# A change to a kernel

A Trainium2 kernel in Tile. Each change is traced through the code before it is run; then its result is given, and at the end why.

## The inputs

From the reference program:

~~~python
D_MODEL = 1024
BATCH = 1
SEQ = 256
DEPTH = 1
DEC_BATCH = 8
DEC_SEQ = 1
PAST_LEN = 1024
PAGE_SIZE = 128
MIX_WIDTH = D_MODEL
H_RET = 8
D_RET = MIX_WIDTH // (2 * H_RET)
H_ATT = 8
D_HEAD = MIX_WIDTH // (2 * H_ATT)
RET_W = H_RET * D_RET
ATT_W = H_ATT * D_HEAD
H_IDX = 8
D_IDX = 64
TOPK_MAX = 256
N_EXPERTS = 32
TOP_K = 4
D_FF = D_MODEL
SWIGLU_LIMIT = 7.0
SWIGLU_ALPHA = 1.702
ROPE_THETA = 10000.0
EPS = 1e-6
CHUNK = 128
Q_BLOCK = 128
IN_COLS = 4 * RET_W + 3 * ATT_W + H_IDX * D_IDX + D_IDX + H_IDX
kernel_name = 'hymba_retention_dsa_moe_adaln_step'
F32 = jnp.float32
_drawn_inputs = setup_inputs
def setup_inputs(seed: int = 0) -> dict:
    key = jax.random.key(seed)
    ks = jax.random.split(key, 32)
    n_pages = PAST_LEN // PAGE_SIZE
    n_used = DEC_BATCH * n_pages
    n_pool = n_used + n_used // 4
    def nrm(k, shape, scale):
        return jax.random.normal(k, shape, F32) * scale
    page_table = jax.random.permutation(ks[0], n_pool)[:n_used].reshape(DEC_BATCH, n_pages).astype(jnp.int32)
    return {
        'x_prompt': nrm(ks[1], (BATCH, SEQ, D_MODEL), 1.0),
        'x_sample': nrm(ks[2], (DEC_BATCH, DEC_SEQ, D_MODEL), 1.0),
        'cache_k': nrm(ks[3], (DEPTH, n_pool, PAGE_SIZE, H_ATT, D_HEAD), 1.0),
        'cache_v': nrm(ks[4], (DEPTH, n_pool, PAGE_SIZE, H_ATT, D_HEAD), 1.0),
        'cache_idx_k': nrm(ks[5], (DEPTH, n_pool, PAGE_SIZE, D_IDX), 1.0),
        'state_ret': nrm(ks[6], (DEPTH, DEC_BATCH, H_RET, D_RET, D_RET), 1.0),
        'page_table': page_table,
        'c_prompt': nrm(ks[7], (BATCH, D_MODEL), 1.0),
        'c_sample': nrm(ks[8], (DEC_BATCH, D_MODEL), 1.0),
        'ada_w': nrm(ks[9], (DEPTH, D_MODEL, 6 * D_MODEL), 0.5 * D_MODEL ** -0.5),
        'ada_b': nrm(ks[10], (DEPTH, 6 * D_MODEL), 0.02),
        'norm1_w': 1.0 + nrm(ks[11], (DEPTH, D_MODEL), 0.02),
        'w_in': nrm(ks[12], (DEPTH, D_MODEL, IN_COLS), D_MODEL ** -0.5),
        'q_norm_w': 1.0 + nrm(ks[13], (DEPTH, D_HEAD), 0.02),
        'k_norm_w': 1.0 + nrm(ks[14], (DEPTH, D_HEAD), 0.02),
        'idx_k_norm_w': 1.0 + nrm(ks[15], (DEPTH, D_IDX), 0.02),
        'ret_gn_w': 1.0 + nrm(ks[16], (DEPTH, RET_W), 0.02),
        'w_out': nrm(ks[17], (DEPTH, MIX_WIDTH, D_MODEL), MIX_WIDTH ** -0.5),
        'norm2_w': 1.0 + nrm(ks[18], (DEPTH, D_MODEL), 0.02),
        'router_w': nrm(ks[19], (DEPTH, D_MODEL, N_EXPERTS), D_MODEL ** -0.5),
        'router_b': nrm(ks[20], (DEPTH, N_EXPERTS), 0.01),
        'w_gate_up': nrm(ks[21], (DEPTH, N_EXPERTS, D_MODEL, 2 * D_FF), D_MODEL ** -0.5),
        'b_gate_up': nrm(ks[22], (DEPTH, N_EXPERTS, 2 * D_FF), 0.01),
        'w_down': nrm(ks[23], (DEPTH, N_EXPERTS, D_FF, D_MODEL), D_FF ** -0.5),
        'b_down': nrm(ks[24], (DEPTH, N_EXPERTS, D_MODEL), 0.01),
    }
def setup_inputs(seed=0):
    import zlib
    import numpy as np
    out = dict(_drawn_inputs(seed))
    spreads = {}
    factors = {'cache_k': 3.323,
     'cache_idx_k': 2.851,
     'q_norm_w': 8.0,
     'k_norm_w': 8.236,
     'idx_k_norm_w': 2.908,
     'ret_gn_w': 7.647,
     'router_b': 9.304,
     'b_gate_up': 28.694,
     'b_down': 35.625,
     'norm2_w': 3.842}
    for name, (base, spread) in spreads.items():
        noise = np.random.default_rng([zlib.crc32(name.encode()), seed]).standard_normal(out[name].shape)
        drawn = base * np.exp(spread * noise) if base else spread * noise
        out[name] = __import__('jax').numpy.asarray(drawn.astype(out[name].dtype))
    for name, factor in factors.items():
        out[name] = (out[name] * factor).astype(out[name].dtype)
    return out
~~~

## The kernel

This version passes the check below. Parts that the changes do not touch are left out, as marked.

~~~python
import math
from contextlib import ExitStack
import numpy as np
import concourse.bass as bass
import concourse.tile as tile
from concourse import mybir
from concourse._compat import with_exitstack
from concourse.masks import make_identity
F32 = mybir.dt.float32
BF16 = mybir.dt.bfloat16
I32 = mybir.dt.int32
AF = mybir.ActivationFunctionType
# ... lines 13 to 15 left out
D = 1024
# ... lines 17 to 19 left out
NE, CAP = 32, 64
# ... lines 21 to 23 left out
RING, RING2 = 4, 10
SPILL_AT = 15
def _consts():
# ... lines 27 to 37 left out
    cp, sp = rot(np.arange(256))
# ... lines 39 to 80 left out
    def pack(d):
        off, o, parts = {}, 0, []
        for k, v in d.items():
            v = np.asarray(v, f).reshape(128, -1)
            off[k] = (o, v.shape[1])
            o += v.shape[1]
# ... lines 87 to 89 left out
@with_exitstack
def hybrid_step(ctx, tc, A, O, KP, KT, DEC, poff, toff, dbg=None, stop=None):
# ... lines 92 to 109 stand in the diff
        wq[0] += 1
        return v
    ident = per.tile([128, 128], F32, name="ident")
    make_identity(nc, ident)
    epsc = per.tile([128, 1], F32, name="epsc")
    V.memset(epsc, EPS)
    ones_b = per.tile([128, 128], BF16, name="ones_b")
    V.memset(ones_b, 1.0)
    kp = per.tile([128, KP.shape[1]], F32, name="kp")
    def P(n, rows=128):
# ... lines 120 to 142 stand in the diff
        return ps.tile([128, 512], F32, name="tr", bufs=2)
    def smp():
        return ps.tile([128, 512], F32, name="sm", bufs=1)
    def thp():
        return ps.tile([128, 512], F32, name="th", bufs=2)
    def t2():
        return b2.tile([128, 512], F32, name="t2")
    def t1():
        return b1.tile([128, 128], F32, name="t1")
    def t8():
        return b8.tile([128, 2048], F32, name="t8")
    def s1():
        return s1p.tile([128, 128], F32, name="s1")
    def s4t():
        return s4.tile([128, D], F32, name="s4")
    def heads(ap, n):
        return ap.rearrange("p (h d) -> p h d", h=n)
    def transpose(out, in_):
        k = in_.shape[0]
        T.transpose(out, in_, ident[:k, :k])
    cr = b4.tile([32, D], F32, name="t4")
    V.memset(cr, 0.0)
    nc.sync.dma_start(cr[0:1, :], A["c_prompt"])
    nc.sync.dma_start(cr[1:9, :], A["c_sample"])
# ... lines 167 to 173 stand in the diff
    V.tensor_copy(cT, pt[:, :256].rearrange("p (a b) -> p a b", a=8))
    def ada_rows(w, cols):
        t = t2()
        G.memset(t, 0.0)
# ... lines 178 to 180 left out
    def ada_part(b, k0, k1, between=None):
# ... lines 182 to 184 left out
        for k in range(k0, k1):
            w = wtile(A["ada_w"][0, 128 * k:128 * k + 128, 2048 * b:2048 * b + 2048], [128, 2048])
            for j in range(4):
                T.matmul(pa[32 * j:32 * j + 32, :], cT[:, k, :], w[:, 512 * j:512 * j + 512],
                         start=(k == k0), stop=(k == k1 - 1))
            if between is not None:
                between(k)
        V.tensor_add(ada[:, b], pa, bias if k0 == 0 else ada[:, b])
# ... lines 193 to 204 stand in the diff
        V.scalar_tensor_tensor(ada[sl, b], ada[sl, b], 1.0, nw[sl], op0=ALU.add, op1=ALU.mult)
    kt_ = prep.tile([128, KT.shape[1]], F32, name="kt")
    def C(n, rows=128):
# ... lines 208 to 215 stand in the diff
            V.memset(x[0:32, 2, :], 0.0)
            nc.sync.dma_start(x[0:8, 2, :], A["x_sample"].rearrange("b t d -> (b t) d"))
            nc.sync.dma_start(x[:, 0:2, :], A["x_prompt"][0].rearrange("(c p) d -> p c d", p=128))
        if k == 3:
            for g in range(4):
                nc.sync.dma_start(pt32[:, g:g + 1], bass.AP(tensor=ptab.tensor, offset=ptab.offset + 16 * g, ap=[[1, 16], [0, 8], [1, 1]]))
# ... lines 222 to 236 left out
    for q in range(4):
        transpose(pt[:, 128 * q:128 * q + 128], ada[:, 0, 128 * q:128 * q + 128])
    V.tensor_copy(AB, pt.rearrange("p (a b) -> p a b", a=4))
    def rms(src, rows, n, scr):
        ss = prep.tile([128, 2], F32, name="rs", bufs=4)
        S.activation(scr, src, AF.Square, accum_out=ss[:rows, 0:1])
        S.activation(ss[:rows, 1:2], ss[:rows, 0:1], AF.Sqrt, bias=epsc[:rows], scale=1.0 / n)
# ... lines 244 to 250 stand in the diff
        xn = b4.tile([128, D], F32, name="t4")
        r = rms(x[:rows, c], rows, D, xn[:rows])
        V.tensor_scalar(xn[:rows], x[:rows, c], r[:rows], None, op0=ALU.mult)
        xns.append(xn)
    for kk in range(4):
# ... lines 256 to 260 left out
        for u in range(2):
            k = 2 * kk + u
            j, q = divmod(k, 4)
            S.activation(hT[:, k, 0:256], pt[:, 256 * u:256 * u + 256], AF.Identity,
                         bias=AB[:, q, 32 * j:32 * j + 1], scale=AB[:, q, 64 + 32 * j:65 + 32 * j])
    G.memset(hT[:, :, 256:288], 0.0)
    pt = trp()
# ... lines 268 to 288 stand in the diff
    def cached_index_keys(g2):
        o = s8.tile([128, 2048], F32, name="s8").rearrange("p (g q m) -> p g q m", g=2, q=8)
        for gg in range(2):
            t = s4t()
            g = 2 * g2 + gg
            G.indirect_dma_start(out=t, out_offset=None, in_=ikv,
# ... lines 295 to 300 left out
        return o
    ik_first = cached_index_keys(0)
# ... lines 303 to 319 stand in the diff
    def rope(out, z, which, c, n, scr):
        rows = z.shape[0]
# ... lines 322 to 331 left out
        rows = z.shape[0]
# ... lines 333 to 362 left out
        return prep.tile([128, 4, 256], F32, name="qkT", bufs=3)
    def rowst():
        return prep.tile([128, 2, 512], F32, name="rows", bufs=3)
# ... lines 366 to 371 left out
    for c in range(3):
        o = pk[:, 128 * c:128 * c + 72] if c < 2 else smk[0:32, :72]
# ... lines 374 to 383 stand in the diff
        rope(o[:, 0:1], z[:, None, :], "idx_k_norm_w", c, 1, t1)
        return o
    for c in range(2):
        z = t1()
        S.activation(z[:, :72], pk[:, 128 * c:128 * c + 72], AF.Copy)
        V.tensor_scalar(iw[:, c], z[:, 64:72], wsc, None, op0=ALU.mult)
# ... lines 390 to 400 left out
    V.tensor_copy(iks[:, :64], o[:, 0])
    iqT = qkt("iqT")
    for c in range(2):
        z, o = t2(), t2()
        S.activation(z, pq[c], AF.Copy)
        rope(heads(o, 8), heads(z, 8), "one", c, 8, t2)
# ... lines 407 to 416 stand in the diff
        V.tensor_copy(heads(sw, 2)[:, 1], iq_s[:, 0])
        pt = thp()
        transpose(pt[:, 0:128], iq_s.rearrange("p e d -> p (e d)"))
        transpose(pt[:, 128:256], sw)
        for e in range(2):
            for f in range(2):
                src = pt[64 * e:64 * e + 64, 128 * f:128 * f + 128].rearrange("p (j t) -> p t j", j=4)[:, 0:8]
                V.tensor_copy(iqx[64 * e:64 * e + 64, :, (e + f) % 2:8:2], src)
        wx = s1()[:32]
        V.memset(wx, 0.0)
        for j in range(4):
# ... lines 428 to 434 stand in the diff
        for g2 in range(2):
            kt = cached_index_keys(g2) if g2 else ik_first
            rl = s4t()
# ... lines 438 to 444 left out
            for c in range(8):
                T.matmul(pcv[:, c, 4 * g2:4 * g2 + 4], rl[:, 128 * c:128 * c + 128], wsel[:, 4 * g2:4 * g2 + 4],
                         start=True, stop=True)
        pt = thp()
        T.matmul(pt[:, :72], C("repT", 32), iks, start=True, stop=True)
        rep = s1()
# ... lines 451 to 457 stand in the diff
        V.tensor_reduce(s2[:, 1], wj[:, 0:8].rearrange("p (j e) -> p e j", e=2), axis=AX.X, op=ALU.add)
        V.scalar_tensor_tensor(s2[:, 0], s2[:, 0], 0.0, s2[:, 1], op0=ALU.max, op1=ALU.mult)
# ... lines 460 to 506 stand in the diff
        cef = ce.rearrange("p c b -> p (c b)")
        pt = thp()
        T.matmul(pt[:, :144], tri_b, cef, start=True, stop=False)
        for d in range(1, 9):
# ... lines 511 to 535 stand in the diff
        V.tensor_scalar(fm[:, 0], fm[:, 0], -BIG, None, op0=ALU.mult)
        pr_ = thp()
        for b in range(8):
            oh = s4.tile([128, 8, 256], BF16, name="s4")
            for c in range(8):
                V.tensor_scalar(oh[:, c], iota_b, pos[:, c, b:b + 1], None, op0=ALU.is_equal)
            for h in range(2):
# ... lines 543 to 551 stand in the diff
    G.memset(mixT[:, :, 256:288], 0.0)
    def normed(col, w, outp, outs):
        pc, sm = zblock(col)
        tt = qkt(w)
        for c in range(2):
            z, o = t2(), t2()
            S.activation(z, pc[c], AF.Copy)
            head_norm(heads(z, 8), 8, t2)
            rope(heads(o, 8), heads(z, 8), w, c, 8, t2)
            if outp is not None:
                G.dma_start(O[outp][0, 0, 128 * c:128 * c + 128].rearrange("t h d -> t (h d)"), o)
            to_T(tt[:, :, 128 * c:128 * c + 128], o)
# ... lines 564 to 570 stand in the diff
        return tt, o
    def sample_rows(n, o):
        dst = O[n].rearrange("l b t h d -> (l b t) (h d)")
        for j in range(4):
            G.dma_start(dst[:, 128 * j:128 * j + 128], o[32 * j:32 * j + 8, :])
# ... lines 576 to 580 left out
        t = t8() if c else b4.tile([128, D], F32, name="t4")
# ... lines 582 to 592 left out
    for c in range(2):
        nk = 128 * (c + 1)
        rl = big(c)
        def put(hs, pv):
# ... lines 597 to 608 stand in the diff
        V.tensor_add(sc, sc, cau[:, 256 - nk:])
        ams.append(sc)
# ... lines 611 to 615 left out
    av = rowst()
# ... lines 617 to 623 stand in the diff
    rk_pc, rk_sm = zblock(512)
    rkT = qkt("rkT")
    kd = rowst()
    for c in range(2):
        z, o = t2(), t2()
        S.activation(z, rk_pc[c], AF.Copy)
        rope(heads(o, 8), heads(z, 8), "eighth", c, 8, t2)
        to_T(rkT[:, :, 128 * c:128 * c + 128], o)
        G.tensor_mul(heads(kd[:, c], 8), heads(o, 8), C("kdec")[:, :, None].to_broadcast([128, 8, 64]))
    z = t1()
    S.activation(z, rk_sm[:, :128], AF.Copy)
# ... lines 635 to 641 stand in the diff
    ck = A["cache_k"].rearrange("l n p h d -> (l n p) (h d)")
    cv = A["cache_v"].rearrange("l n p h d -> (l n p) (h d)")
    def gather(src, b, h):
        t = kgp.tile([128, 512], F32, name="kg")
# ... lines 646 to 659 stand in the diff
                V.tensor_copy(qx[64 * e:64 * e + 64, j, :, 2 * j + e], qkn[64 * e:64 * e + 64, 0, 32 * j + 4 * g2:32 * j + 4 * g2 + 4])
        pS = thp()
        for h in range(2):
            kts = []
            for b in range(4):
                kg = gather(ck, 4 * g2 + b, h)
# ... lines 666 to 671 left out
            for j in range(4):
                for b in range(4):
                    T.matmul(pS[32 * b:32 * b + 32, 128 * h:128 * h + 128], qx[:, j, b, :],
                             kts[b][:, 128 * j:128 * j + 128], start=(j == 0), stop=(j == 3))
        for j in range(4):
            for b in range(4):
# ... lines 678 to 688 stand in the diff
        V.reciprocal(st[:, 2:3], st[:, 1:2])
        V.tensor_scalar(s, s, st[:, 2:3], None, op0=ALU.mult)
        pn = s1()
        V.tensor_scalar(pn, C("pnm")[:, 128 * g2:128 * g2 + 128], s[:, 256:257], None, op0=ALU.mult)
# ... lines 693 to 696 left out
        pT = s2p.tile([128, 512], F32, name="s2")
# ... lines 698 to 705 left out
        om = s2p.tile([128, 512], F32, name="s2")
# ... lines 707 to 719 left out
    def prompt_scores(c):
        nk = 128 * (c + 1)
        s = big(c)
        def put(hs, pv):
            n = pv.shape[1]
# ... lines 725 to 731 stand in the diff
            S.activation(s[:, h, :nk], s[:, h, :nk], AF.Exp, bias=st[:, 0, h:h + 1], scale=0.125, accum_out=st[:, 1, h:h + 1])
        V.reciprocal(st[:, 2], st[:, 1])
        for h in (0, 4):
            V.tensor_mul(s[:, h:h + 4, :nk], s[:, h:h + 4, :nk], st[:, 2, h:h + 4, None].to_broadcast([128, 4, nk]))
# ... lines 736 to 738 left out
        pT = [b4.tile([128, D], F32, name="t4").rearrange("p (h t) -> p h t", h=8) for _ in range(c + 1)]
# ... lines 740 to 783 left out
    S.dma_start(gnw, bass.AP(tensor=a.tensor, offset=a.offset, ap=[[0, 128], [1, 512]]))
# ... lines 785 to 790 left out
        rows = o.shape[0]
# ... lines 792 to 813 left out
    dec = b4.tile([128, D], F32, name="t4").rearrange("p (h i) -> p h i", h=8)
    S.dma_start(dec, DEC.rearrange("p (h i) -> p h i", h=8))
    for c in range(2):
        inn = b4.tile([128, D], F32, name="t4").rearrange("p (h i) -> p h i", h=8)
# ... lines 818 to 827 left out
        else:
# ... lines 829 to 835 left out
            for e in range(2):
                V.tensor_mul(o4[:, e], pb[e][:, :256].rearrange("p (j v) -> p j v", j=4), qd[:, e, :, None].to_broadcast([128, 4, 64]))
            V.tensor_add(o, o, po)
        group_norm(heads(o, 8), heads(rg[:, c], 8), 8, t2)
# ... lines 840 to 846 stand in the diff
    transpose(pt[:, 0:128], rq_s)
# ... lines 848 to 851 left out
    G.memset(qb, 0.0)
# ... lines 853 to 857 left out
    om = s2p.tile([128, 512], F32, name="s2")
# ... lines 859 to 869 left out
    V.tensor_reduce(qs, heads(qk, 2), axis=AX.X, op=ALU.add)
    o = s1()
    kv = s1()
    V.tensor_mul(heads(o, 2), heads(pm[:, :128], 2), C("g1r")[:, :, None].to_broadcast([128, 2, 64]))
    V.tensor_mul(heads(kv, 2), heads(rv_s, 2), qs[:, :, None].to_broadcast([128, 2, 64]))
    V.tensor_add(o, o, kv)
    V.tensor_mul(rg_s, rg_s, gnw_s)
    group_norm(heads(o, 2), heads(rg_s, 2), 2, s1)
# ... lines 878 to 884 stand in the diff
                 C("selt")[:, :, None].to_broadcast([128, 8, 64]))
    for j in range(4):
        S.activation(st_[:, j], st_[:, j], AF.Copy, scale=C("g1s")[:, j:j + 1])
        pv = thp()
        for e in range(2):
            T.matmul(pv[64 * e:64 * e + 64, :], C("ones")[32 * j:32 * j + 32, 0:64], vx[32 * j:32 * j + 32, 512 * e:512 * e + 512],
# ... lines 891 to 895 left out
    if stop == "mixp":
        nc.sync.dma_start(dbg["mixT"], mixT)
        pre.close()
        psx.close()
        return
# ... lines 901 to 906 stand in the diff
    comb = lat.tile([128, 3, NE], F32, name="comb")
    rankm = lat.tile([128, 2, NE], F32, name="rankm")
    cnt = lat.tile([128, NE], F32, name="cnt")
# ... lines 910 to 932 stand in the diff
        if c < 2:
            for n in range(2):
# ... lines 935 to 941 stand in the diff
            return
        sm = smp()
        for k in range(8):
            for j in range(4):
                T.matmul(sm[32 * j:32 * j + 32, :256], mixT[:, k, 256:288], wot[k // 2][:, k % 2, 256 * j:256 * j + 256], start=(k == 0), stop=(k == 7))
        o4 = b4.tile([128, D], F32, name="t4")
        V.tensor_copy(o4[:, :256], sm[:, :256])
# ... lines 949 to 963 stand in the diff
            for k0 in (0, 4):
# ... lines 965 to 967 left out
                S.activation(h2T[:, k0:k0 + 4, 128 * c:128 * c + 128], pt.rearrange("p (k t) -> p k t", k=4), AF.Copy)
# ... lines 969 to 973 left out
    def router(c):
        rows = 128 if c < 2 else 8
# ... lines 976 to 980 left out
        m8 = prep.tile([128, 8], F32, name="m8", bufs=2)
# ... lines 982 to 1016 left out
    V.tensor_copy(cnt, pr[:, 96:128])
    V.tensor_reduce(cmax, cnt, axis=AX.X, op=ALU.max)
# ... lines 1019 to 1040 stand in the diff
        px = pm_.tile([128, 512], F32, name="px").rearrange("p (k t) -> p k t", k=8)
        for k in range(8):
            for c in range(2):
                T.matmul(px[:, k, 8:64], h2[:, c, 128 * k:128 * k + 128], oh[:, c], start=(c == 0), stop=(c == 1))
# ... lines 1045 to 1065 left out
        V.tensor_scalar(hb[0], hb[0], 7.0, None, op0=ALU.min)
        S.activation(sg, hb[0], AF.Sigmoid, scale=1.702)
        V.tensor_scalar(hb[1], hb[1], 7.0, -7.0, op0=ALU.min, op1=ALU.max)
        V.scalar_tensor_tensor(hb[1], hb[1], 1.0, hb[0], op0=ALU.add, op1=ALU.mult)
        V.tensor_mul(sg, sg, hb[1])
        at = sg.rearrange("p (q j t) -> p q j t", q=4, j=2)
        py = pm_.tile([128, 512], F32, name="py")
# ... lines 1073 to 1079 stand in the diff
            transpose(pt[:, 128 * c:128 * c + 128], og[:, c])
        gT = mp.tile([128, 256], F32, name="gT")
        V.tensor_copy(gT, pt[:, :256])
        if first:
            V.tensor_scalar(accs, ys, gsc, None, op0=ALU.mult)
        elif gsc is not None:
            V.scalar_tensor_tensor(accs, ys, gsc, accs, op0=ALU.mult, op1=ALU.add)
        for c in range(2):
# ... lines 1088 to 1090 left out
            for n in range(2):
                sl = slice(512 * n, 512 * n + 512)
# ... lines 1093 to 1097 left out
    def spill():
        n = CAP - 8
        with tc.If(nc.values_load(cmi[0:1, 0:1], min_val=0, max_val=256) > n):
# ... lines 1101 to 1105 left out
            with tc.For_i(0, -(-256 // n) - 1, 1):
# ... lines 1107 to 1110 left out
                with tc.For_i(0, NE, 1) as ev:
                    left = nc.values_load(ci[0:1, bass.ds(ev, 1)], min_val=0, max_val=256)
                    with tc.If(left > 0):
# ... lines 1114 to 1118 left out
                        gt_ = [wtile(wgu[bass.ds(ev, 1), 128 * k:128 * k + 128, :], [128, 2048]) for k in range(8)]
                        dn_ = [wtile(wdn[bass.ds(ev, 1), 256 * k:256 * k + 256, :].rearrange("o (k p) n -> p (o k) n", p=128), [128, 2, D])
                               for k in range(4)]
# ... lines 1122 to 1129 stand in the diff
            transpose(pt[:32, 128 * c:128 * c + 128], comb[:, c])
        T.matmul(pt[:32, 256:384], comb[:32, 2], P("s64", 32), start=True, stop=True)
        V.tensor_copy(cT2, pt[:32, :384].rearrange("p (c t) -> p c t", c=3))
        for c in range(2):
            for n in range(2):
                sl = slice(512 * n, 512 * n + 512)
                pz = pm_.tile([128, 512], F32, name=f"pz{n}")
                T.matmul(pz, cT2[:, c], bd[:, sl], start=True, stop=True)
                V.tensor_add(accp[:, c, sl], accp[:, c, sl], pz)
        py = pm_.tile([128, 512], F32, name="py")
# ... lines 1140 to 1151 stand in the diff
        expert(lambda k: gt_[k], lambda k: dn_[k // 2][:, k % 2], e,
               lambda b: biasT[:, 8 * b:8 * b + 8, e],
               lambda c: rankm[:, c, e:e + 1], lambda c: comb[:, c, e:e + 1], gs[:, e:e + 1], first=(e == 0))
        if e == 1:
# ... lines 1156 to 1165 stand in the diff
    V.tensor_mul(accs, accs, g2s)
    V.tensor_add(xs2, xs2, accs)
    ys_out = O["y_sample"].rearrange("b t d -> (b t) d")
    for n in range(2):
        nc.sync.dma_start(ys_out[:, 512 * n:512 * n + 512], xs2[64 * n:64 * n + 8])
# ... lines 1171 to 1174 left out
def build(nc, inputs, debug=(), stop=None):
    arrays, A, O = {}, {}, {}
    for n, a in inputs.items():
        a = np.ascontiguousarray(a)
        arrays[f"in_{n}"] = a
        A[n] = nc.dram_tensor(f"in_{n}", a.shape, mybir.dt.from_np(a.dtype), kind="ExternalInput").ap()
# ... lines 1181 to 1185 left out
    for s, n in _OUTS:
        O[n] = nc.dram_tensor(f"out_{n}", s, F32, kind="ExternalOutput").ap()
    dbg = {n: nc.dram_tensor(f"dbg_{n}", s, F32, kind="ExternalOutput").ap() for n, s in debug}
    with tile.TileContext(nc) as tc:
        hybrid_step(tc, A, O, KP, KT, DEC, poff, toff, dbg=dbg, stop=stop)
# ... lines 1191 to 1198 left out
~~~

## The check

Each version is built for the chip and then run in the instruction-level simulator with its race detector on. The run must end, and the outputs must be finite and agree with the reference within bounds. A version can fail by a data race, a semaphore race, a deadlock, NaN or inf, wrong values, a read of memory that it has not written, or a refusal by the build. The simulator fills memory that was never written with NaN and refuses most reads of bytes that still belong to an earlier tile. Tile gives a tile its slot at its first write; tiles of one tag take their slots in the order in which the code first writes them, while other ready work may be reordered; a deadlock over slots is found when the kernel is built.

## Change 1, to the kernel above

~~~diff
--- before.py
+++ after.py
@@ -92,18 +92,20 @@
     nc = tc.nc
     dbg = dbg or {}
     V, S, G, T = nc.vector, nc.scalar, nc.gpsimd, nc.tensor
-    def pool(name, bufs=1, space=None):
+    def pool(name, bufs=1, space=None, side=None):
         kw = {} if space is None else {"space": space}
+        if side is not None:
+            kw["side"] = side
         return tc.tile_pool(name=name, bufs=bufs, reuse_waits="tile", **kw)
     ringp = ctx.enter_context(pool("ring", RING))
     per = ctx.enter_context(pool("per"))
     drp = ctx.enter_context(pool("dram", 1, bass.MemoryType.DRAM))
     rings = [ringp] * RING
     wq = [0]
-    def wtile(src, shape):
+    def wtile(src, shape, rows=128):
         w = rings[wq[0] % len(rings)].tile([128, 2048], F32, name="w")
         n = int(np.prod(shape[1:]))
-        v = w[:, :n]
+        v = w[:rows, :n]
         if len(shape) == 3:
             v = v.rearrange("p (a b) -> p a b", a=shape[1])
         nc.sync.dma_start(v, src)
@@ -120,23 +122,24 @@
         o, w = poff[n]
         return kp[:rows, o:o + w]
     x = per.tile([128, 3, D], F32, name="x")
-    ada = per.tile([128, 3, 512], F32, name="ada")
     mixT = per.tile([128, 8, 288], F32, name="mixT")
     biasT = per.tile([128, 16, NE], F32, name="biasT")
     tri_b = per.tile([128, 128], BF16, name="tri_b")
     psx = ExitStack()
     ps = psx.enter_context(pool("ps", 1, PSUM))
     pre = ExitStack()
+    s8 = pre.enter_context(pool("s8", 1))
+    s4 = pre.enter_context(pool("s4", 2))
+    kgp = pre.enter_context(pool("kgp", 5))
+    pe = pre.enter_context(pool("pe"))
     prep = pre.enter_context(pool("pre"))
     b8 = pre.enter_context(pool("b8", 1))
     b4 = pre.enter_context(pool("b4", 4))
     b2 = pre.enter_context(pool("b2", 5))
     b1 = pre.enter_context(pool("b1", 4))
-    s8 = pre.enter_context(pool("s8", 1))
-    s4 = pre.enter_context(pool("s4", 2))
     s2p = pre.enter_context(pool("s2p", 2))
     s1p = pre.enter_context(pool("s1p", 5))
-    kgp = pre.enter_context(pool("kgp", 5))
+    ada = prep.tile([128, 3, 512], F32, name="ada")
     def acc():
         return ps.tile([128, 512], F32, name="acc", bufs=3)
     def trp():
@@ -167,7 +170,7 @@
     sg = b4.tile([32, D], F32, name="t4")
     S.activation(sg, cr, AF.Sigmoid)
     V.tensor_mul(sg, sg, cr)
-    cT = prep.tile([128, 8, 32], F32, name="cT")
+    cT = pe.tile([128, 8, 32], F32, name="cT")
     pt = trp()
     for k in range(8):
         transpose(pt[:, 32 * k:32 * k + 32], sg[:, 128 * k:128 * k + 128])
@@ -193,12 +196,12 @@
     adad = drp.tile([2, 128, 512], F32, name="adad")
     def ada_rows_out(b):
         nc.sync.dma_start(adad[b - 1], ada[:, b])
-    def ada_prompt(out, b, j):
-        nc.sync.dma_start(out.rearrange("p (n d) -> p n d", n=2),
-                          adad[b - 1].rearrange("(j r) d -> r j d", r=32)[0:1, j:j + 2, :].to_broadcast([128, 2, 512]))
-    def ada_sample(out, b, j):
-        nc.sync.dma_start(out.rearrange("p (n d) -> p n d", n=2),
-                          adad[b - 1].rearrange("(j r) d -> r j d", r=32)[1:9, j:j + 2, :])
+    def ada_prompt(q, out, b, j):
+        q.dma_start(out.rearrange("p (n d) -> p n d", n=2),
+                    adad[b - 1].rearrange("(j r) d -> r j d", r=32)[0:1, j:j + 2, :].to_broadcast([128, 2, 512]))
+    def ada_sample(q, out, b, j):
+        q.dma_start(out.rearrange("p (n d) -> p n d", n=2),
+                    adad[b - 1].rearrange("(j r) d -> r j d", r=32)[1:9, j:j + 2, :])
     def fold(b, w, j0):
         sl = slice(32 * j0, 32 * j0 + 64)
         nw = ada_rows(A[w], [(j0, 0), (j0 + 1, 512)])
@@ -208,8 +211,8 @@
         o, w = toff[n]
         return kt_[:rows, o:o + w]
     ptab = A["page_table"]
-    pt32 = prep.tile([128, 4], I32, name="pt32")
-    ptb = prep.tile([128, 64], I32, name="ptb")
+    pt32 = pe.tile([128, 4], I32, name="pt32")
+    ptb = pe.tile([128, 64], I32, name="ptb")
     bgr = t8()[:NE]
     def early_loads(k):
         if k == 1:
@@ -244,7 +247,7 @@
         r = prep.tile([128, 1], F32, name="rr", bufs=4)
         V.reciprocal(r[:rows], ss[:rows, 1:2])
         return r
-    hT = prep.tile([128, 8, 288], F32, name="hT")
+    hT = pe.tile([128, 8, 288], F32, name="hT")
     xns = []
     for c in range(3):
         rows = 128 if c < 2 else 32
@@ -268,21 +271,21 @@
     for k in range(8):
         transpose(pt[:, 32 * k:32 * k + 32], xns[2][:32, 128 * k:128 * k + 128])
     pv = pt[:, :256].rearrange("p (j q t) -> p q j t", j=2, q=4)
-    tm = prep.tile([128, 4, 2, 8], F32, name="tm")
+    tm = pe.tile([128, 4, 2, 8], F32, name="tm")
     Av = AB.rearrange("p q (h j r) -> p h q j r", h=2, j=2)
     hs = hT[:, :, 256:264].rearrange("p (j q) t -> p q j t", j=2)
     for j in range(2):
         V.tensor_mul(tm[:, :, j], pv[:, :, j, 0:8], Av[:, 1, :, j, 1:9])
         V.tensor_add(hs[:, :, j], tm[:, :, j], Av[:, 0, :, j, 1:9])
-    ptf = prep.tile([128, 4], F32, name="ptf")
+    ptf = pe.tile([128, 4], F32, name="ptf")
     V.tensor_copy(ptf, pt32)
     V.tensor_scalar(ptf, ptf, 8.0, C("kg8"), op0=ALU.mult, op1=ALU.add)
-    gidx = prep.tile([128, 4], I32, name="gidx")
+    gidx = pe.tile([128, 4], I32, name="gidx")
     V.tensor_copy(gidx, ptf)
-    pay = prep.tile([128, 64, 2], BF16, name="pay")
+    pay = pe.tile([128, 64, 2], BF16, name="pay")
     G.tensor_copy(pay[:, :, 0], ptb)
     G.tensor_copy(pay[:, :, 1], C("pidx").to_broadcast([128, 64]))
-    iota_b = prep.tile([128, 256], BF16, name="iota_b")
+    iota_b = pe.tile([128, 256], BF16, name="iota_b")
     G.tensor_copy(iota_b, C("iota256"))
     G.tensor_copy(tri_b, C("tri"))
     ikv = A["cache_idx_k"][0].rearrange("n (g k) d -> (n g) (k d)", g=8)
@@ -303,17 +306,17 @@
     cosv = C("cos").rearrange("p (c d) -> p c d", c=3)
     sinv = C("sin").rearrange("p (c d) -> p c d", c=3)
     tab = {"one": (cosv, sinv)}
-    nw = prep.tile([128, 3, 64], F32, name="nw")
+    nw = pe.tile([128, 3, 64], F32, name="nw")
     for n, w in enumerate(("q_norm_w", "k_norm_w", "idx_k_norm_w")):
         a = A[w]
         S.dma_start(nw[:, n], bass.AP(tensor=a.tensor, offset=a.offset, ap=[[0, 128], [1, 64]]))
-        tc_, ts_ = prep.tile([128, 3, 64], F32, name="tc", bufs=4), prep.tile([128, 3, 64], F32, name="ts", bufs=4)
+        tc_, ts_ = pe.tile([128, 3, 64], F32, name="tc", bufs=4), pe.tile([128, 3, 64], F32, name="ts", bufs=4)
         bc = lambda ap, k: ap[:, None, :].to_broadcast([128, 3, k])
         G.tensor_mul(tc_, cosv, bc(nw[:, n], 64))
         G.tensor_mul(ts_[:, :, 0:32], sinv[:, :, 0:32], bc(nw[:, n, 32:64], 32))
         G.tensor_mul(ts_[:, :, 32:64], sinv[:, :, 32:64], bc(nw[:, n, 0:32], 32))
         tab[w] = (tc_, ts_)
-    tc_, ts_ = prep.tile([128, 3, 64], F32, name="tc", bufs=4), prep.tile([128, 3, 64], F32, name="ts", bufs=4)
+    tc_, ts_ = pe.tile([128, 3, 64], F32, name="tc", bufs=4), pe.tile([128, 3, 64], F32, name="ts", bufs=4)
     G.tensor_scalar(tc_, cosv, 0.125, None, op0=ALU.mult)
     G.tensor_scalar(ts_, sinv, 0.125, None, op0=ALU.mult)
     tab["eighth"] = (tc_, ts_)
@@ -374,10 +377,10 @@
         for k in range(8):
             T.matmul(o, hT[:, k, 128 * c:128 * c + (128 if c < 2 else 32)], wi[k // 3][:, k % 3, 512:584], start=(k == 0), stop=(k == 7))
     pq, smq = zmm([(w[:, :, 0:512], 3 * i) for i, w in enumerate(wi)], 512)
-    ikT = prep.tile([128, 256], F32, name="ikT")
-    iw = prep.tile([128, 2, 8], F32, name="iw")
+    ikT = pe.tile([128, 256], F32, name="ikT")
+    iw = pe.tile([128, 2, 8], F32, name="iw")
     wsc = 8.0 ** -0.5 * 64.0 ** -0.5
-    iks = prep.tile([32, 72], F32, name="iks")
+    iks = pe.tile([32, 72], F32, name="iks")
     def ik_rows(z, rows, c):
         o = t1()[:rows, :].rearrange("p (e d) -> p e d", e=2)
         head_norm(z[:, None, :], 1, t1)
@@ -407,10 +410,10 @@
         to_T(iqT[:, :, 128 * c:128 * c + 128], o)
     iq_s0 = t1()
     S.activation(iq_s0, smq[:, :128], AF.Copy)
-    iq_s = prep.tile([128, 2, 64], F32, name="iq_s")
+    iq_s = pe.tile([128, 2, 64], F32, name="iq_s")
     rope(iq_s, heads(iq_s0, 2), "one", 2, 2, t1)
     def sample_index():
-        iqx = prep.tile([128, 8, 32], F32, name="iqx")
+        iqx = pe.tile([128, 8, 32], F32, name="iqx")
         G.memset(iqx, 0.0)
         sw = s1()
         V.tensor_copy(heads(sw, 2)[:, 0], iq_s[:, 1])
@@ -428,7 +431,7 @@
             V.tensor_scalar(wx[:, 32 * j:32 * j + 8], iks[:, 64:72], C("xm", 32)[:, j:j + 1], None, op0=ALU.mult)
         pt = thp()
         transpose(pt[:, 0:32], wx)
-        wsel = prep.tile([128, 8], F32, name="wsel")
+        wsel = pe.tile([128, 8], F32, name="wsel")
         V.tensor_copy(wsel, pt[:, 0:8])
         psc = thp()
         pcv = psc[:, :72].rearrange("p (c b) -> p c b", c=9)
@@ -451,7 +454,7 @@
         V.tensor_copy(rep[:, :72], pt[:, :72])
         pr = s1()
         V.tensor_mul(heads(pr, 2), iq_s, rep[:, None, 0:64].to_broadcast([128, 2, 64]))
-        s2 = prep.tile([128, 3, 2], F32, name="s2")
+        s2 = pe.tile([128, 3, 2], F32, name="s2")
         V.tensor_reduce(s2[:, 0], heads(pr, 2), axis=AX.X, op=ALU.add)
         wj = s1()
         V.tensor_mul(wj[:, 0:8], rep[:, 64:72], C("hsel"))
@@ -460,47 +463,47 @@
         V.tensor_reduce(s2[:, 2, 0:1], s2[:, 0], axis=AX.X, op=ALU.add)
         V.tensor_scalar(wj[:, 8:16], C("selt"), s2[:, 2, 0:1], None, op0=ALU.mult)
         T.matmul(pcv[:, 8], C("e0"), wj[:, 8:16], start=True, stop=True)
-        raw = prep.tile([128, 9, 8], F32, name="raw")
+        raw = pe.tile([128, 9, 8], F32, name="raw")
         V.tensor_copy(raw, pcv)
-        sp = prep.tile([128, 9, 8], F32, name="spd")
+        sp = pe.tile([128, 9, 8], F32, name="spd")
         V.tensor_copy(sp[:, 0:8], raw[:, 0:8])
         V.tensor_scalar(sp[:, 8], raw[:, 8], C("padc"), None, op0=ALU.add)
         def count(s, thr, n):
-            ge = prep.tile([128, 3, 9, 8], BF16, name="ge", bufs=2)
+            ge = pe.tile([128, 3, 9, 8], BF16, name="ge", bufs=2)
             if thr is None:
                 V.tensor_scalar(ge[:, 0], s, 0.0, None, op0=ALU.is_ge)
             else:
                 V.tensor_tensor(ge, s[:, None].to_broadcast([128, 3, 9, 8]), thr[:, :, None, :].to_broadcast([128, 3, 9, 8]), op=ALU.is_ge)
             pt = thp()
             T.matmul(pt[:, :72 * n], ones_b, ge.rearrange("p i c b -> p (i c b)")[:, :72 * n], start=True, stop=True)
-            c = prep.tile([128, 3, 8], F32, name="cnt", bufs=2)
+            c = pe.tile([128, 3, 8], F32, name="cnt", bufs=2)
             V.tensor_reduce(c[:, :n], pt[:, :72 * n].rearrange("p (i c b) -> p i b c", i=n, c=9), axis=AX.X, op=ALU.add)
             return c
         n = count(sp, None, 1)
-        sig = prep.tile([128, 8], F32, name="sig")
-        k2 = prep.tile([128, 8], F32, name="k2")
+        sig = pe.tile([128, 8], F32, name="sig")
+        k2 = pe.tile([128, 8], F32, name="k2")
         V.tensor_scalar(sig, n[:, 0], float(KTOP_S), None, op0=ALU.is_ge)
         V.tensor_scalar(k2, sig, float(2 * KTOP_S - PAST - 2), float(PAST + 2 - KTOP_S), op0=ALU.mult, op1=ALU.add)
         V.tensor_scalar(sig, sig, 2.0, -1.0, op0=ALU.mult, op1=ALU.add)
-        sg_ = prep.tile([128, 9, 8], F32, name="sgn")
+        sg_ = pe.tile([128, 9, 8], F32, name="sgn")
         V.tensor_mul(sg_, raw, sig[:, None, :].to_broadcast([128, 9, 8]))
         V.tensor_scalar(sg_[:, 8], sg_[:, 8], C("padc"), None, op0=ALU.add)
         offs = C("offs").rearrange("p (t i) -> p t i", i=3).bitcast(I32)
-        pref = prep.tile([128, 8], I32, name="pref")
+        pref = pe.tile([128, 8], I32, name="pref")
         V.memset(pref, 0)
         for t in range(16):
             bit = 30 - 2 * t
-            cand = prep.tile([128, 3, 8], I32, name="cand", bufs=2)
+            cand = pe.tile([128, 3, 8], I32, name="cand", bufs=2)
             V.tensor_tensor(cand, offs[:, t, :, None].to_broadcast([128, 3, 8]), pref[:, None, :].to_broadcast([128, 3, 8]), op=ALU.bitwise_or)
             n = count(sg_, cand.bitcast(F32), 3)
             V.tensor_tensor(n, n, k2[:, None, :].to_broadcast([128, 3, 8]), op=ALU.is_ge)
-            up = prep.tile([128, 8], I32, name="up", bufs=2)
+            up = pe.tile([128, 8], I32, name="up", bufs=2)
             with nc.allow_low_precision("counts up to 3"):
                 V.tensor_reduce(up, n.rearrange("p i b -> p b i"), axis=AX.X, op=ALU.add)
             V.scalar_tensor_tensor(pref, up, bit, pref, op0=ALU.logical_shift_left, op1=ALU.bitwise_or)
-        thr = prep.tile([128, 8], F32, name="thr")
+        thr = pe.tile([128, 8], F32, name="thr")
         V.tensor_mul(thr, pref.bitcast(F32), sig)
-        ce = prep.tile([128, 9, 16], BF16, name="ce")
+        ce = pe.tile([128, 9, 16], BF16, name="ce")
         tb = thr[:, None, :].to_broadcast([128, 9, 8])
         V.tensor_tensor(ce[:, :, 0:8], sp, tb, op=ALU.is_gt)
         V.tensor_tensor(ce[:, :, 8:16], sp, tb, op=ALU.is_equal)
@@ -511,25 +514,25 @@
             T.matmul(pt[:, 16 * d:144], ones_b, cef[:, :144 - 16 * d], start=False, stop=(d == 8))
         for c in range(9):
             T.matmul(pt[:, 144:160], ones_b, cef[:, 16 * c:16 * c + 16], start=(c == 0), stop=(c == 8))
-        px = prep.tile([128, 10, 16], F32, name="px")
+        px = pe.tile([128, 10, 16], F32, name="px")
         V.tensor_copy(px, pt[:, :160].rearrange("p (c b) -> p c b", c=10))
-        need = prep.tile([128, 8], F32, name="need")
+        need = pe.tile([128, 8], F32, name="need")
         V.tensor_scalar(need, px[:, 9, 0:8], -1.0, float(KTOP_S), op0=ALU.mult, op1=ALU.add)
         nb = need[:, None, :].to_broadcast([128, 9, 8])
-        sel = prep.tile([128, 9, 8], BF16, name="sel")
-        es = prep.tile([128, 9, 8], F32, name="es")
+        sel = pe.tile([128, 9, 8], BF16, name="sel")
+        es = pe.tile([128, 9, 8], F32, name="es")
         V.tensor_tensor(es, px[:, 0:9, 8:16], nb, op=ALU.is_lt)
         V.tensor_mul(es, es, ce[:, :, 8:16])
         V.tensor_add(sel, es, ce[:, :, 0:8])
-        pos = prep.tile([128, 9, 8], F32, name="pos")
+        pos = pe.tile([128, 9, 8], F32, name="pos")
         V.tensor_tensor(pos, px[:, 0:9, 8:16], nb, op=ALU.min)
         V.tensor_add(pos, pos, px[:, 0:9, 0:8])
         V.scalar_tensor_tensor(pos, pos, 1.0, sel, op0=ALU.add, op1=ALU.mult)
         V.tensor_scalar(pos, pos, -1.0, None, op0=ALU.add)
         pt = thp()
         T.matmul(pt[:, 0:8], ones_b, sel[:, 8], start=True, stop=True)
-        fl = prep.tile([128, 2, 8], F32, name="fl")
-        fm = prep.tile([128, 2, 2], F32, name="fm")
+        fl = pe.tile([128, 2, 8], F32, name="fl")
+        fm = pe.tile([128, 2, 2], F32, name="fm")
         V.tensor_mul(fl, pt[:, None, 0:8].to_broadcast([128, 2, 8]), C("bg").rearrange("p (g b) -> p g b", g=2))
         V.tensor_reduce(fm[:, 0], fl, axis=AX.X, op=ALU.add)
         V.tensor_scalar(fm[:, 1], fm[:, 0], BIG, -BIG, op0=ALU.mult, op1=ALU.add)
@@ -543,9 +546,9 @@
                 o = 4 * b + 2 * h
                 for c in range(8):
                     T.matmul(pr_[:, o:o + 2], oh[:, c, 128 * h:128 * h + 128], pay[:, 8 * b + c, :], start=(c == 0), stop=(c == 7))
-        rw = prep.tile([128, 16, 2], F32, name="rw")
+        rw = pe.tile([128, 16, 2], F32, name="rw")
         V.tensor_copy(rw, pr_[:, :32].rearrange("p (s e) -> p s e", e=2))
-        rowi = prep.tile([128, 16], I32, name="rowi")
+        rowi = pe.tile([128, 16], I32, name="rowi")
         V.scalar_tensor_tensor(rowi, rw[:, :, 0], float(PAGE), rw[:, :, 1], op0=ALU.mult, op1=ALU.add)
         return rowi, fm
     rowi, fmask = sample_index()
@@ -564,7 +567,7 @@
         z = t1()
         S.activation(z, sm[:, :128], AF.Copy)
         head_norm(heads(z, 2), 2, t1)
-        o = prep.tile([128, 128], F32, name=w + "s")
+        o = pe.tile([128, 128], F32, name=w + "s")
         rope(heads(o, 2), heads(z, 2), w, 2, 2, t1)
         if outs is not None:
             sample_rows(outs, o)
@@ -597,12 +600,12 @@
             S.activation(rl[:, hs, :nk], pv, AF.Relu)
         qk_banks(nk, lambda h: (iqT[64 * (h % 2):64 * (h % 2) + 64, h // 2, 128 * c:128 * c + 128],
                                 ikT[64 * (h % 2):64 * (h % 2) + 64, 0:nk]), put)
-        sc = prep.tile([128, 256], F32, name="sc", bufs=2)[:, :nk]
+        sc = pe.tile([128, 256], F32, name="sc", bufs=2)[:, :nk]
         V.scalar_tensor_tensor(sc, rl[:, 0, :nk], iw[:, c, 0:1], cau[:, 256 - nk:], op0=ALU.mult, op1=ALU.add)
         for h in range(1, 8):
             V.scalar_tensor_tensor(sc, rl[:, h, :nk], iw[:, c, h:h + 1], sc, op0=ALU.mult, op1=ALU.add)
         for r in range(KTOP_P // 8):
-            m8 = prep.tile([128, 8], F32, name="m8", bufs=2)
+            m8 = pe.tile([128, 8], F32, name="m8", bufs=2)
             V.max(m8, sc)
             V.match_replace(sc, m8, sc, PADV)
         V.tensor_scalar(sc, sc, -2.0e38, -BIG, op0=ALU.is_gt, op1=ALU.mult)
@@ -617,7 +620,7 @@
     for c in range(2):
         S.activation(av[:, c], pc[c], AF.Copy)
         G.dma_start(O["v_prompt"][0, 0, 128 * c:128 * c + 128].rearrange("t h d -> t (h d)"), av[:, c])
-    av_s = prep.tile([128, 128], F32, name="av_s")
+    av_s = pe.tile([128, 128], F32, name="av_s")
     V.tensor_copy(av_s, sm[:, :128])
     sample_rows("v_sample", av_s)
     ada_part(2, 0, 3)
@@ -635,7 +638,7 @@
     rk_s = prep.tile([128, 128], F32, name="rk_s")
     rope(heads(rk_s, 2), heads(z, 2), "eighth", 2, 2, t1)
     def expand(rows):
-        o = prep.tile([128, 512], F32, name="av_x")
+        o = pe.tile([128, 512], F32, name="av_x")
         V.tensor_mul(o.rearrange("p (j d) -> p j d", j=4), rows[:, None, :].to_broadcast([128, 4, 128]),
                      C("selg")[:, :, None].to_broadcast([128, 4, 128]))
         return o
@@ -646,14 +649,14 @@
         G.indirect_dma_start(out=t, out_offset=None, in_=src,
                              in_offset=bass.IndirectOffsetOnAxis(ap=rowi[:, 2 * b + h:2 * b + h + 1], axis=0))
         return t
-    qkn = prep.tile([128, 2, 128], F32, name="qkn")
+    qkn = pe.tile([128, 2, 128], F32, name="qkn")
     pt = thp()
     transpose(pt[:, 0:128], aq_s)
     transpose(pt[:, 128:256], ak_s)
     V.tensor_copy(qkn, pt[:, :256].rearrange("p (a b) -> p a b", a=2))
     av_x = expand(av_s)
     def sample_attention(g2):
-        qx = prep.tile([128, 4, 4, 32], F32, name="qx")
+        qx = pe.tile([128, 4, 4, 32], F32, name="qx")
         G.memset(qx, 0.0)
         for e in range(2):
             for j in range(4):
@@ -678,11 +681,11 @@
                 t = 4 * g2 + b
                 T.matmul(pS[32 * b:32 * b + 32, 256:257], qx[:, j, b, :], qkn[:, 1, 32 * j + t:32 * j + t + 1],
                          start=(j == 0), stop=(j == 3))
-        s = prep.tile([128, 257], F32, name="ss_")
+        s = pe.tile([128, 257], F32, name="ss_")
         V.tensor_copy(s, pS[:, :257])
         V.tensor_scalar(s[:, 255:256], s[:, 255:256], fmask[:, 0, g2:g2 + 1], None, op0=ALU.add)
         V.tensor_scalar(s[:, 256:257], s[:, 256:257], fmask[:, 1, g2:g2 + 1], None, op0=ALU.add)
-        st = prep.tile([128, 3], F32, name="sst", bufs=2)
+        st = pe.tile([128, 3], F32, name="sst", bufs=2)
         V.tensor_reduce(st[:, 0:1], s, axis=AX.X, op=ALU.max)
         V.tensor_scalar(st[:, 0:1], st[:, 0:1], -0.125, None, op0=ALU.mult)
         S.activation(s, s, AF.Exp, bias=st[:, 0:1], scale=0.125, accum_out=st[:, 1:2])
@@ -725,7 +728,7 @@
             V.tensor_add(s[:, hs, :nk], pv, ams[c][:, None, :].to_broadcast([128, n, nk]))
         qk_banks(nk, lambda h: (aqT[64 * (h % 2):64 * (h % 2) + 64, h // 2, 128 * c:128 * c + 128],
                                 akT[64 * (h % 2):64 * (h % 2) + 64, h // 2, 0:nk]), put)
-        st = prep.tile([128, 3, 8], F32, name="st", bufs=2)
+        st = pe.tile([128, 3, 8], F32, name="st", bufs=2)
         V.tensor_reduce(st[:, 0], s[:, :, :nk], axis=AX.X, op=ALU.max)
         V.tensor_scalar(st[:, 0], st[:, 0], -0.125, None, op0=ALU.mult)
         for h in range(8):
@@ -840,7 +843,7 @@
         to_T(mixT[:, 0:4, 128 * c:128 * c + 128], o)
     def state_ap(a, j):
         return bass.AP(tensor=a.tensor, offset=a.offset + j * 8192, ap=[[64, 128], [32768, 8], [1, 64]])
-    st_ = s8.tile([128, 2048], F32, name="s8").rearrange("p (j b v) -> p j b v", j=4, b=8)
+    st_ = t8().rearrange("p (j b v) -> p j b v", j=4, b=8)
     for j in range(4):
         S.dma_start(st_[:, j], state_ap(A["state_ret"], j))
     pt = thp()
@@ -878,7 +881,7 @@
     pt = thp()
     transpose(pt[:, 0:128], o)
     V.tensor_copy(mixT[:, 0:4, 256:264], pt[:, :128].rearrange("p (j t) -> p j t", j=4)[:, :, 0:8])
-    vx = s4t()
+    vx = b4.tile([128, D], F32, name="t4")
     V.tensor_mul(vx.rearrange("p (e t v) -> p e t v", e=2, t=8)[:, 0], rv_s[:, None, 0:64].to_broadcast([128, 8, 64]),
                  C("selt")[:, :, None].to_broadcast([128, 8, 64]))
     V.tensor_mul(vx.rearrange("p (e t v) -> p e t v", e=2, t=8)[:, 1], rv_s[:, None, 64:128].to_broadcast([128, 8, 64]),
@@ -901,6 +904,7 @@
     wo = A["w_out"][0].rearrange("(k p) n -> p k n", p=128)
     wot = [wtile(wo[:, 2 * k:2 * k + 2, :], [128, 2, D]) for k in range(4)]
     pre.close()
+    ring2 = ctx.enter_context(pool("ring2", RING2))
     lat = ctx.enter_context(pool("lat"))
     h2 = lat.tile([128, 2, D], F32, name="h2")
     h2Ts = lat.tile([128, 8, 8], F32, name="h2Ts")
@@ -910,23 +914,24 @@
     cmax = lat.tile([128, 1], F32, name="cmax")
     cmi = lat.tile([128, 1], I32, name="cmi")
     gs = lat.tile([128, NE], F32, name="gs")
-    ring2 = ctx.enter_context(pool("ring2", RING2))
     rings[:] = [ring2] * RING2 + [ringp] * RING
     wq[0] = 0
     pre = ExitStack()
-    prep = pre.enter_context(pool("pre3"))
-    b4 = pre.enter_context(pool("b43", 4))
+    prep = pre.enter_context(pool("pre3", 1, side="right"))
+    b4 = pre.enter_context(pool("b43", 3, side="right"))
     g1b, shb, scb = [prep.tile([128, D], F32, name=n) for n in ("g1b", "shb", "scb")]
-    srows = prep.tile([8, 3, D], F32, name="srows")
-    for i, (t, b, j) in enumerate(((g1b, 1, 0), (shb, 1, 2), (scb, 2, 0))):
-        ada_sample(srows[:, i], b, j)
-        ada_prompt(t, b, j)
+    for t, b, j in ((g1b, 1, 0), (shb, 1, 2), (scb, 2, 0)):
+        ada_prompt(G, t, b, j)
+    def sample_row(b, j):
+        t = b4.tile([128, D], F32, name="t4")[:8]
+        ada_sample(G, t, b, j)
+        return t
     rw_ = prep.tile([128, 8, NE], F32, name="rw_")
     S.dma_start(rw_, A["router_w"][0].rearrange("(k p) e -> p k e", p=128))
     rb = prep.tile([128, NE], F32, name="rb")
     a = A["router_b"]
     S.dma_start(rb, bass.AP(tensor=a.tensor, offset=a.offset, ap=[[0, 128], [1, NE]]))
-    h2T = prep.tile([128, 8, 256], F32, name="h2T")
+    h2T = mixT
     selb = prep.tile([128, 3, NE], BF16, name="selb")
     G.memset(comb, 0.0)
     def out_proj(c):
@@ -935,7 +940,7 @@
                 pc = acc()
                 for k in range(8):
                     T.matmul(pc, mixT[:, k, 128 * c:128 * c + 128], wot[k // 2][:, k % 2, 512 * n:512 * n + 512], start=(k == 0), stop=(k == 7))
-                t = b4.tile([128, D], F32, name="t4")[:, :512]
+                t = prep.tile([128, 512], F32, name="t2", bufs=1)
                 sl = slice(512 * n, 512 * n + 512)
                 V.tensor_mul(t, pc, g1b[:, sl])
                 V.tensor_add(x[:, c, sl], x[:, c, sl], t)
@@ -949,15 +954,17 @@
         t = b4.tile([128, D], F32, name="t4")[:8]
         for j in range(4):
             S.dma_start(t[:, 256 * j:256 * j + 256], o4[32 * j:32 * j + 8, :256])
-        V.tensor_mul(t, t, srows[:, 0])
+        V.tensor_mul(t, t, sample_row(1, 0))
         V.tensor_add(x[:8, 2], x[:8, 2], t)
     def norm2(c):
         rows = 128 if c < 2 else 8
         dst = h2[:, c] if c < 2 else b4.tile([128, D], F32, name="t4")[:8]
+        if c == 2:
+            scs, shs = sample_row(2, 0), sample_row(1, 2)
         r = rms(x[:rows, c], rows, D, dst)
         for n in range(2):
             sl = slice(512 * n, 512 * n + 512)
-            sc_, sh_ = (scb[:, sl], shb[:, sl]) if c < 2 else (srows[:, 2, sl], srows[:, 1, sl])
+            sc_, sh_ = (scb[:, sl], shb[:, sl]) if c < 2 else (scs[:, sl], shs[:, sl])
             V.scalar_tensor_tensor(dst[:, sl], x[:rows, c, sl], r[:rows], sc_, op0=ALU.mult, op1=ALU.mult)
             V.tensor_add(dst[:, sl], dst[:, sl], sh_)
         if c < 2:
@@ -1019,22 +1026,19 @@
     V.tensor_copy(cmi, cmax)
     pre.close()
     psx.close()
-    late = ctx.enter_context(pool("late"))
-    mp = ctx.enter_context(pool("moe", 2))
+    late = ctx.enter_context(pool("late", 1, side="right"))
+    mp = ctx.enter_context(pool("moe", 1, side="right"))
     pm_ = ctx.enter_context(pool("pm", 1, PSUM))
     iota2 = P("iota2")
     accp = late.tile([128, 2, D], F32, name="accp")
-    g2b = late.tile([128, D], F32, name="g2b")
-    xs2 = late.tile([128, 512], F32, name="xs2")
-    g2s = late.tile([128, 512], F32, name="g2s")
     mx2 = per.tile([128, 8, 288], F32, name="mixT").rearrange("p a b -> p (a b)")
     xgs = [mx2[:, 512 * i:512 * i + 512].rearrange("p (k t) -> p k t", k=8) for i in range(2)]
     accs = mx2[:, 1024:1536]
     for t in xgs:
         V.tensor_copy(t[:, :, 0:8], h2Ts)
     def expert(wg, wd, i, bias, rank, gate, gsc, first=False):
-        oh = mp.tile([128, 2, 56], F32, name="oh")
-        og = mp.tile([128, 2, 128], F32, name="og")
+        oh = mp.tile([128, 2, 56], F32, name="oh", bufs=2)
+        og = mp.tile([128, 2, 128], F32, name="og", bufs=2)
         for c in range(2):
             G.tensor_scalar(oh[:, c], iota2[:, 8:64], rank(c), None, op0=ALU.is_equal)
             G.tensor_scalar(og[:, c], iota2, rank(c), gate(c), op0=ALU.is_equal, op1=ALU.mult)
@@ -1073,7 +1077,7 @@
         for k in range(8):
             for n in range(2):
                 T.matmul(py[64 * n:64 * n + 64, :], at[:, k % 4, k // 4, :], wd(k)[:, 512 * n:512 * n + 512], start=(k == 0), stop=(k == 7))
-        ys = mp.tile([128, 512], F32, name="ys")
+        ys = mp.tile([128, 512], F32, name="ys", bufs=2)
         S.activation(ys, py, AF.Copy)
         pt = pm_.tile([128, 512], F32, name="pt", bufs=2)
         for c in range(2):
@@ -1122,8 +1126,7 @@
                         expert(lambda k: gt_[k], lambda k: dn_[k // 2][:, k % 2], 0, lambda b: bcol[:, 8 * b:8 * b + 8],
                                lambda c: col[:, c:c + 1], lambda c: col[:, 2 + c:3 + c], None)
     def output_bias():
-        bd = mp.tile([NE, D], F32, name="bd", bufs=1)
-        S.dma_start(bd, A["b_down"][0])
+        bd = wtile(A["b_down"][0], [128, D], NE)
         cT2 = mp.tile([32, 3, 128], F32, name="cT2", bufs=1)
         pt = pm_.tile([128, 512], F32, name="pt", bufs=2)
         for c in range(2):
@@ -1140,12 +1143,6 @@
         for n in range(2):
             T.matmul(py[64 * n:64 * n + 64, :], cT2[:, 2, 0:64], bd[:, 512 * n:512 * n + 512], start=True, stop=True)
         V.tensor_add(accs, accs, py)
-        ada_prompt(g2b, 2, 2)
-        V.memset(g2s, 0.0)
-        V.memset(xs2, 0.0)
-        for n in range(2):
-            S.dma_start(g2s[64 * n:64 * n + 8], adad[1, 32 * (2 + n) + 1:32 * (2 + n) + 9, :])
-            S.dma_start(xs2[64 * n:64 * n + 8], x[:8, 2, 512 * n:512 * n + 512])
     for e in range(NE):
         gt_ = [wtile(wgu[e, 128 * k:128 * k + 128, :], [128, 2048]) for k in range(8)]
         dn_ = [wtile(wdn[e].rearrange("(k p) n -> p k n", p=128)[:, 2 * k:2 * k + 2], [128, 2, D]) for k in range(4)]
@@ -1156,10 +1153,17 @@
             output_bias()
         if e == SPILL_AT:
             spill()
+    g2 = rings[wq[0] % len(rings)].tile([128, 2048], F32, name="w")
+    g2b, g2s, xs2 = g2[:, :D], g2[:, D:D + 512], g2[:, D + 512:]
+    ada_prompt(nc.sync, g2b, 2, 2)
+    V.memset(g2[:, D:], 0.0)
+    for n in range(2):
+        nc.sync.dma_start(g2s[64 * n:64 * n + 8], adad[1, 32 * (2 + n) + 1:32 * (2 + n) + 9, :])
+        nc.sync.dma_start(xs2[64 * n:64 * n + 8], x[:8, 2, 512 * n:512 * n + 512])
     for c in range(2):
         for n in range(2):
             sl = slice(512 * n, 512 * n + 512)
-            t = mp.tile([128, 512], F32, name="ys")
+            t = mp.tile([128, 512], F32, name="ys", bufs=2)
             V.tensor_mul(t, accp[:, c, sl], g2b[:, sl])
             V.tensor_add(x[:, c, sl], x[:, c, sl], t)
         nc.sync.dma_start(O["y_prompt"][0, 128 * c:128 * c + 128], x[:, c])
~~~

### Trace

1. The diff, in order.
 - `pool` gains `side`; `wtile` gains `rows`.
 - `ada` moves from `per` to `prep`. `s8`, `s4`, `kgp` and a new `pe` open before `prep`.
 - About fifty tiles, from `cT` to `rowi`, move from `prep` to `pe` with shapes, names and bufs kept.
 - `ada_prompt` and `ada_sample` take a queue.
 - `st_` moves from the `s8` tag to `t8()`; `vx` moves from `s4t()` to the `t4` tag.
 - `ring2` opens before `lat`; `pre3` and `b43` (4 to 3 bufs) go to the right side.
 - `srows` becomes `sample_row`, taking tag `t4`; `h2T = mixT`; the projection scratch becomes `prep` tag `t2`.
 - `late` and `moe` go right, and `moe` defaults to 1 buf, with `oh`, `og`, `ys` at 2.
 - `bd` becomes a ring tile; `g2b`, `g2s`, `xs2` become slices of one last ring tile.

2. Does any tile in the first `pre` stack outlive it? `ada` is written by `ada_part` and read by `fold`, the `AB` transposes and `ada_rows_out`. After `pre.close()` the printed consumers use `adad`, a DRAM tile in `drp`, which is opened on `ctx`. `rowi` and `fmask` feed only the gathers and the attention. `cT` feeds `ada_part`, whose last printed call is before the close. `comb`, `rankm` and `cnt` are in `lat`. Nothing moved is read late.

3. Do tags clash inside `pe`? `cnt` (bufs 2), `tc` and `ts` (bufs 4, four uses each), `m8`, `sc` (bufs 2, two kept in `ams`), `ge`, `cand`, `up` keep their counts. `st` in `prompt_scores` is apart from `sst`, and `sc` from `ss_`. The two `w + "s"` names differ. In the `t` loop the live tiles per trip are one `cand`, one `ge`, one `cnt`, one `up`, at t=0, t=7 and t=15 alike. No tag gains a live tile.

4. `st_` on `t8`, one 8 KiB slot. Earlier holders are `bgr`, `big(1)` in the index scores and `big(1)` in `prompt_scores(1)`. The state load is written after the retention loop, so each earlier holder has had its last read in program order. `st_` is [128, 4, 8, 64] = 2048 floats, the full slot. Could a later `t8()` arise while it lives? Printed lines show none; lines 848-857, 859-869 and 891-895 are left out.

5. `vx` on `t4`, four slots. `dec` and the per-`c` `inn` end with the loop, so printed lines leave room for `vx`. It is 1024 floats: `e=2, t=8, v=64` gives 1024, matching. Both halves are written before the matmul reads `vx[32 * j:32 * j + 32, 512 * e:...]`.

6. `ring2` now overlays the first-stack addresses. It has 10 × 8 KiB, across `s8` (8), `s4` (8), `kgp` (10), `pe` and beyond. Its first weight DMA could arrive while those bytes are read; the pools are created with `reuse_waits="tile"` and Tile orders reused bytes. The stacks nest: `pre` closes `s1p` down to `s8` before `ring2` opens. On the right, `b43` and `pre3` close before `late` and `moe` open, and on `ctx` the right pools sit above the left ones. Order holds.

7. Space. Late on, `ring2`, ring and `lat` are unchanged. The right side loses `h2T` (8 KiB), `srows` (12 KiB) and one `t4` (4 KiB) and gains a 2 KiB `t2`. The MoE stage loses 8 KiB of `late` and the second buffers. In the first stage `ada`'s 6 KiB only changes pool. No total grows.

8. `h2T = mixT`: does `norm2` destroy inputs of a later projection? `out_proj(0)` reads columns 0:128, and `norm2(0)` writes `h2T[:, k0:k0 + 4, 0:128]` after it, since it needs `x[:, 0]`. `out_proj(1)` reads 128:256; `norm2(1)` writes just those. The sample rows read 256:288, and `h2Ts` takes their output, so those columns stay intact. Each overwrite has its readers earlier in code whatever the interleaving of `c`. Column width 288 against 256 changes only the stride.

9. `mx2` takes tag `mixT` in `per`, one slot. Its first write, `V.tensor_copy(t[:, :, 0:8], h2Ts)`, waits for release of `mixT`, whose accessors now include the router matmuls. These precede it in code and wait on nothing from `mx2`. Closed without a cycle.

10. `t4` with three slots, run by hand. `out_proj(2)`: `o4` slot 0, `t` slot 1, `sample_row(1, 0)` slot 2; all three live at the multiply. Then `norm2(2)`: `dst` is named first but unwritten; `scs` takes slot 0 after `o4`'s DMAs, `shs` slot 2 after the multiply, and `dst`, first written by the Square in `rms`, slot 1 after the add into `x`. Three live, three slots, none waits on a later one. For c = 0, 1 `dst` is `h2[:, c]`. Lines 976-980 and 982-1016 are left out.

11. `sample_row` on GpSimd: source `[1:9, j:j+2, :]` is 8 × 2 × 512, destination `[8, 1024]` viewed likewise. Both are fp32, so no cast. The reads wait on `ada_rows_out` through the `adad` tile; the queue changes from sync to software DGE, where the Trainium skill asks that a dependent DMA wait for the earlier semaphore, and Tile emits that. Values: (1,0), (2,0), (1,2) match `srows` 0, 2, 1.

12. `bd`: `wtile(..., [128, D], NE)` gives n = 1024 and `w[:32, :1024]`, equal to the [32, 1024] source. Matmuls read K = 32 rows against `cT2` [32, ...]. At e = 1 it takes index 24, 24 % 14 = 10, a `ringp` slot freed by earlier expert matmuls. Its readers do not wait on expert 2.

13. Expert single buffers: `gT` is written by one copy and read within the same expert, so one slot only delays. Do `hb[0]` and `hb[1]` share a tag? Their allocation is in 1045-1065, left out, so nothing can be concluded. Final `ys` keeps 2.

14. Last ring tile: 32·12 + 1 + 12 = 397, 397 % 14 = 5, `ring2`. Columns 0:1024 come from `ada_prompt`, all 128 rows. The memset covers 1024:2048, then DMAs fill rows 0:8 and 64:72 of `g2s` and `xs2`. All reads (`g2b[:, sl]`, `accs * g2s`, `xs2`) see written bytes; same-tile writes are ordered by Tile. `x[:8, 2]` is final since `out_proj(2)`.

15. Forecast: no printed line leads to a failure. The riskiest new access is `norm2` writing `mixT`, closed by the matching column slices 128c:128c+128. Residual doubt is the one-buffer `moe` default and hidden users of `t8` and `t4`.

Verdict before the run: it passes the check (chance of passing: 80 in 100).

### Result

The version passed the check.

## Why change 1 passed

A near version deadlocked:

~~~text
DeadlockException: Deadlock detected!
Tile w_3116 (needed by I-3117, InstDMACopy from kernel.py::111) is waiting for a slot of tag 'w' (without tag= or offset=, a tile's tag is its name) of pool 'ring' (bufs=4); all of that tag's slots are held by w_2789, w_2791, w_2793, w_2795.
Tile t4_2881 (needed by I-2882, InstDMACopy from kernel.py::954) is waiting for a slot of tag 't4' (without tag= or offset=, a tile's tag is its name) of pool 'b43' (bufs=4); all of that tag's slots are held by t4_2831, t4_2832, t4_2833, t4_2879.
[cut]
~~~

From that version to this one (the hunks that bear on the fault; one other is left out):

~~~diff
--- before.py
+++ after.py
@@ -919,10 +919,12 @@
     pre = ExitStack()
     prep = pre.enter_context(pool("pre3", 1, side="right"))
-    b4 = pre.enter_context(pool("b43", 4, side="right"))
+    b4 = pre.enter_context(pool("b43", 3, side="right"))
     g1b, shb, scb = [prep.tile([128, D], F32, name=n) for n in ("g1b", "shb", "scb")]
-    g1s, shs, scs = [b4.tile([128, D], F32, name="t4")[:8] for _ in range(3)]
-    for p_, s_, b, j in ((g1b, g1s, 1, 0), (shb, shs, 1, 2), (scb, scs, 2, 0)):
-        ada_sample(G, s_, b, j)
-        ada_prompt(G, p_, b, j)
+    for t, b, j in ((g1b, 1, 0), (shb, 1, 2), (scb, 2, 0)):
+        ada_prompt(G, t, b, j)
+    def sample_row(b, j):
+        t = b4.tile([128, D], F32, name="t4")[:8]
+        ada_sample(G, t, b, j)
+        return t
     rw_ = prep.tile([128, 8, NE], F32, name="rw_")
     S.dma_start(rw_, A["router_w"][0].rearrange("(k p) e -> p k e", p=128))
@@ -953,9 +955,11 @@
         for j in range(4):
             S.dma_start(t[:, 256 * j:256 * j + 256], o4[32 * j:32 * j + 8, :256])
-        V.tensor_mul(t, t, g1s)
+        V.tensor_mul(t, t, sample_row(1, 0))
         V.tensor_add(x[:8, 2], x[:8, 2], t)
     def norm2(c):
         rows = 128 if c < 2 else 8
         dst = h2[:, c] if c < 2 else b4.tile([128, D], F32, name="t4")[:8]
+        if c == 2:
+            scs, shs = sample_row(2, 0), sample_row(1, 2)
         r = rms(x[:rows, c], rows, D, dst)
         for n in range(2):
~~~

The easiest place to break was tag `t4` of pool `b43`, now three slots. In the near version `g1s, shs, scs` were written up front and held three of four slots. `g1s` was read last by `V.tensor_mul(t, t, g1s)`, and `shs` and `scs` by `norm2(2)`, which needs `x` after that step. `out_proj(2)` then put `o4` in the fourth slot and needed a fifth for `t`. `o4` is freed only by the DMAs into `t`, so nothing could be released.

The message shows this: `t4_2881`, needed by I-2882, waits while `t4_2831`, `t4_2832`, `t4_2833` (likely the three rows) and `t4_2879` (likely `o4`) hold all four. The wait of `w_3116` on pool `ring` is likely a consequence: its holders are likely the four `wot` tiles. The matmuls of `out_proj(2)` come before the copy that gave `o4` its slot, so the readers still missing are likely those of the other `out_proj` calls, whose order is in left-out lines.

Now `sample_row` writes each row where it is used. First writes run `o4`, `t`, the (1, 0) row, (2, 0), (1, 2), `dst`. Each of the last three can reuse the slot of a tile whose readers do not need the newcomer. The deciding rule, slots given at first write and a cycle found at build, comes from the stated check and the message. A build deadlock gives no program.

The trace in hindsight. The forecast was right. Step 10 decided it by running the three `t4` slots by hand. One phrase there is false: "all three live at the multiply". `o4` is read last by the DMAs into `t`, before the multiply, so two tiles are needed then: `t` and the (1, 0) row. The order of first writes it gives still holds. Step 1's range "from `cT` to `rowi`" is too short: tiles written after `rowi`, such as `sc`, `m8`, `qkn`, `qx`, `ss_` and `st`, move to `pe` too, and only with them does the count reach about fifty.

Step 3's count of two `w + "s"` names rests on left-out calls of `normed`. Steps 4, 5, 9, 10 and 13 also rest partly on left-out lines: later `t8` and `t4` users, the router's reads, and the `hb` allocation. The pass settles those doubts for the build and the simulator; a run on a chip is not run. Recounted and right: `bd` at 24 % 14 = 10, the last tile at 397 % 14 = 5.

To carry over. When rows preloaded into a rotating tag are held across a later phase, or such a tag loses a slot, list the tiles in first-write order and check that each newcomer's slot can be freed without an instruction that needs the newcomer.
